# A change to a kernel

A Trainium2 kernel in raw Bass. Each change is traced through the code before it is run; then its result is given, and at the end why.

## The inputs

From the reference program:

~~~python
D_MODEL = 1024
BATCH = 1
SEQ = 512
DEPTH = 1
GLA_HEADS = 4
GLA_KEY_DIM = D_MODEL // 2
GLA_VALUE_DIM = D_MODEL
GLA_HEAD_K = GLA_KEY_DIM // GLA_HEADS
GLA_HEAD_V = GLA_VALUE_DIM // GLA_HEADS
GATE_RANK = 16
GATE_NORMALIZER = 16.0
CHUNK = 64
POOL_GROUPS = 4
POOL_WIDTH = D_MODEL // 2
POOL_GROUP_W = POOL_WIDTH // POOL_GROUPS
POOL_OUT_GROUP_W = D_MODEL // POOL_GROUPS
POOL_WINDOWS = (2, 4, 8, 16)
N_BRANCHES = 2
D_FF = -(-8 * D_MODEL // (3 * 256)) * 256
IN_WIDTH = 2 * GLA_KEY_DIM + 2 * GLA_VALUE_DIM + 2 * GATE_RANK + POOL_WIDTH + N_BRANCHES * D_MODEL
EPS = 1e-6
ATTN_HEADS = 8
ATTN_HEAD_DIM = 64
ATTN_WIDTH = ATTN_HEADS * ATTN_HEAD_DIM
DILATED_PATTERNS = ((128, 1), (512, 4), (2048, 16))
ATTN_BLOCK = 128
N_BUCKETS = 32
MAX_DISTANCE = 2048
NEG_INF = -1e30
HGRN_HEADS = 8
HGRN_KEY_DIM = 128
HGRN_VAL_DIM = 128
HGRN_FDIM = HGRN_HEADS * HGRN_KEY_DIM
HGRN_WIDTH = HGRN_HEADS * HGRN_VAL_DIM
HGRN_CHUNK = 64
_drawn_inputs = setup_inputs
def setup_inputs(seed=0):
    out = dict(first_inputs(seed))
    for name, value in second_inputs(seed + 1).items():
        if name != "x":
            out[name + "_2"] = value
    return out
def setup_inputs(seed=0):
    import zlib
    import numpy as np
    out = dict(_drawn_inputs(seed))
    spreads = {}
    factors = {'b_decay_fwd': 5.754,
     'b_decay_bwd': 5.541,
     'gla_norm': 3.584,
     'b_ada_2': 3.353,
     'norm_g_2': 2.896,
     'hgrn_onorm_g_2': 4.064,
     'hgrn_lb_2': 5.58}
    for name, (base, spread) in spreads.items():
        noise = np.random.default_rng([zlib.crc32(name.encode()), seed]).standard_normal(out[name].shape)
        drawn = base * np.exp(spread * noise) if base else spread * noise
        out[name] = __import__('jax').numpy.asarray(drawn.astype(out[name].dtype))
    for name, factor in factors.items():
        out[name] = (out[name] * factor).astype(out[name].dtype)
    return out
~~~

## The kernel

This version passes the check below. Parts that the changes do not touch are left out, as marked.

~~~python
import concourse.bass as bass
from concourse import mybir
from contextlib import ExitStack
import numpy as np
P = 128
DM = 1024
L = 512
KT = DM // P
TT = L // P
# ... lines 10 to 15 stand in the diff
D_FF = 2816
FT = D_FF // P
A_HEADS, AE = 8, 64
Q_ORDER = (3, 0, 2, 1)
AW = A_HEADS * AE
H_HEADS = 8
N_BUCKETS, MAX_DISTANCE = 32, 2048
# ... lines 23 to 28 left out
C_LR = 3072
C_U = C_LR + 2 * RANK
# ... lines 31 to 37 left out
U_LR, U_HEAD, U_C, U_POOL, U_BR, U_OUT = 0, 1, 17, 23, 24, 28
# ... lines 39 to 83 left out
def build(nc, inp, out):
# ... lines 85 to 89 left out
    def at(name, kb, shape, dt=f32):
        return nc.alloc_sbuf_tensor_at(name, shape, dt, offset=BASE + int(kb * KB))
    raw = at("raw", 0, [P, 2, 16 * P])
    whi = at("whi", 16, [P, 2, 16 * P], f32r)
    wlo = at("wlo", 32, [P, 2, 16 * P], f32r)
    hhi = at("hhi", 48, [P, KT, L], f32r)
    hlo = at("hlo", 64, [P, KT, L], f32r)
# ... lines 97 to 118 left out
    A0 = 101.5
    mid_col = small[:, 0:8]
    silu_c = small[:, 8:16]
    g2_col = small[:, 16:24]
    xnat = at("xnat", A0 + 16, [P, TT, DM])
    grow = at("grow", A0 + 33, [KT, P])
    vrow = at("vrow", A0 + 32, [P, P])
# ... lines 126 to 139 stand in the diff
    gr = at("gr", A0 + 54, [P, 2, L])
    qe, ke = at("qe", A0 + 58, [P, 2, L]), at("ke", A0 + 62, [P, 2, L])
    kd = at("kd", A0 + 66, [P, 2, L])
    ex = at("ex", A0 + 70, [P, 3, L])
    kdT = at("kdT", A0 + 76, [P, 2, TT, P])
    ga_sc = at("ga_sc", A0 + 80, [P, TT, P])
# ... lines 146 to 189 left out
    with ctx:
        acc = [ctx.enter_context(nc.psum_tensor(f"acc{b}", [P, L], f32)) for b in range(4)]
        M = [ctx.enter_context(nc.psum_tensor(f"mid{b}", [P, L], f32)) for b in range(4)]
        def sem(name):
            return ctx.enter_context(nc.semaphore(name))
        s_acc_free = [sem(f"acc_free{b}") for b in range(4)]
        s_unit_in = [sem(f"unit_in{b}") for b in range(2)]
        s_ada_in = [sem(f"ada_in{b}") for b in range(2)]
        s_a_out = sem("a_out")
        s_a_tr = sem("a_tr")
        s_acc_full = sem("acc_full")
# ... lines 201 to 222 left out
        s_apv = sem("apv")
# ... lines 224 to 234 left out
        s_der = sem("der")
# ... lines 236 to 242 left out
        s_gfin = sem("gfin")
# ... lines 244 to 264 left out
        s_h_out = sem("h_out")
        s_h_rs = sem("h_rs")
# ... lines 267 to 277 left out
        s_kd_tr = sem("kd_tr")
        s_kv = sem("kv")
        s_la = sem("la")
        s_la_abs = sem("la_abs")
        s_la_exp = sem("la_exp")
        s_la_ln = sem("la_ln")
        s_la_min = sem("la_min")
        s_lb = sem("lb")
        s_logit = sem("logit")
        s_mask_src = sem("mask_src")
        s_masks = sem("masks")
        s_merge2 = sem("merge2")
        s_merge_hi = sem("merge_hi")
        s_merge_lo = sem("merge_lo")
        s_merged = sem("merged")
        s_mod = sem("mod")
        s_n_hi = sem("n_hi")
        s_n_lo = sem("n_lo")
# ... lines 296 to 298 left out
        s_norm_lo = sem("norm_lo")
# ... lines 300 to 323 left out
        s_unit_hi = sem("unit_hi")
        s_unit_lo = sem("unit_lo")
# ... lines 326 to 330 left out
        s_wup_in = sem("wup_in")
        s_xT = sem("xT")
        s_x_back = sem("x_back")
        s_x_in = [sem(f"x_in{t}") for t in range(TT)]
# ... lines 335 to 341 left out
        def later(n):
            return not isinstance(n, int) or n > 0
# ... lines 344 to 349 left out
        def cols(t, k):
            return t[:, ds(k, 1), :].rearrange("p a n -> p (a n)") if not isinstance(k, int) else t[:, k, :]
        def col(t, k):
            return t[:, ds(k, 1)] if not isinstance(k, int) else t[:, k:k + 1]
        def vtile(v):
            return v.rearrange("p (a b) -> p a b", b=P)
        def used_before(u, lin=None):
            if isinstance(u, int) and lin is None:
                return first_tile(u - 1) if u >= 2 else 0
            return lin
        def split_hi(act, u, slot, n=16 * P, lin=None):
            act.wait_ge(s_unit_in[slot], unit_count(u, slot))
            if later(used_before(u, lin)):
                act.wait_ge(s_acc_full, used_before(u, lin))
            nc.scalar.activation(whi[:, slot, 0:n], raw[:, slot, 0:n], ACT.Copy).then_inc(s_unit_hi, 1)
        def split_lo(pool, u, slot, n=16 * P):
            pool.wait_ge(s_unit_hi, u + 1)
            nc.gpsimd.tensor_tensor(wlo[:, slot, 0:n], raw[:, slot, 0:n], whi[:, slot, 0:n].bitcast(f32),
                                    ALU.subtract).then_inc(s_unit_lo, 1)
        def unit_count(u, slot):
            return 32 * (u // 2 + 1) if isinstance(u, int) else (u - slot) * 16 + 32
        def raw_free(sp, u):
            if later(u - 1):
                sp.wait_ge(s_unit_lo, u - 1)
        def pe_tile(bank, slot, j, nk, ncol, xh, xl):
            for k in range(nk):
                h = whi[:, slot, k * ncol + j * P:k * ncol + (j + 1) * P]
                lo = wlo[:, slot, k * ncol + j * P:k * ncol + (j + 1) * P]
                nc.tensor.matmul(acc[bank][:, :], h, xh[:, k, :], start=(k == 0), stop=False)
                nc.tensor.matmul(acc[bank][:, :], h, xl[:, k, :], start=False, stop=False)
                last = nc.tensor.matmul(acc[bank][:, :], lo, xh[:, k, :], start=False, stop=(k == nk - 1))
            last.then_inc(s_acc_full, 1)
        def pe_part(bank, slot, j, k0, k1):
            for k in range(k0, k1):
                ws = slice(k * 2 * P + j * P, k * 2 * P + (j + 1) * P)
                nc.tensor.matmul(acc[bank][:, :], whi[:, slot, ws], hhi[:, k, :], start=(k == 0), stop=False)
                nc.tensor.matmul(acc[bank][:, :], whi[:, slot, ws], hlo[:, k, :], start=False, stop=False)
                last = nc.tensor.matmul(acc[bank][:, :], wlo[:, slot, ws], hhi[:, k, :], start=False,
                                        stop=(k == KT - 1))
            if k1 == KT:
                last.then_inc(s_acc_full, 1)
        def pe_values(bank, slot, pair, xh, xl):
            for t in (2 * pair, 2 * pair + 1):
                o = acc[bank][:, (t % 2) * DV:(t % 2 + 1) * DV]
                for k in range(KT):
                    h, lo = whi[:, slot, k * DV:(k + 1) * DV], wlo[:, slot, k * DV:(k + 1) * DV]
                    xs = slice(t * P, (t + 1) * P)
# ... lines 397 to 399 left out
            last.then_inc(s_acc_full, 1)
        def kview(w, c0, n):
            return w.rearrange("(k p) n -> p k n", p=P)[:, :, ds(c0, n)]
        def rawk(slot, nk, ncol, j0=0, n=None):
            return raw[:, slot, 0:nk * ncol].rearrange("p (k n) -> p k n", k=nk)[:, :, j0:j0 + (n or ncol)]
        def TL(u0, c, per=0, i=0):
            t = first_tile(u0) + c
            if isinstance(i, int):
                t += per * i
                return t % 4, t + 1, t // 4
            return t % 4, t + 1 + i * per, t // 4 + i * (per // 4)
        def moved(u0, c, per=0, i=0):
            b, _, free = TL(u0, c, per, i)
            return s_acc_free[b], free + 1
        w_in, w_in2 = inp["w_in"][0], inp["w_in_2"][0]
        w_fin, w_fout = inp["w_ffn_in"][0], inp["w_ffn_out"][0]
# ... lines 416 to 422 left out
        def row_load(eng, name, r):
            v = inp[name]
# ... lines 425 to 429 left out
        def _(sp):
            def load(u, slot, src, nk=KT, ncol=2 * P):
                raw_free(sp, u)
                sp.dma_start(rawk(slot, nk, ncol), src).then_inc(s_unit_in[slot], 32)
            def load_pair(u, slot, w, ca, cb):
                raw_free(sp, u)
                sp.dma_start(rawk(slot, KT, 2 * P, 0, P), kview(w, ca, P)).then_inc(s_unit_in[slot], 16)
                sp.dma_start(rawk(slot, KT, 2 * P, P, P), kview(w, cb, P)).then_inc(s_unit_in[slot], 16)
            xn = inp["x"][0].rearrange("(t p) d -> t p d", p=P)
# ... lines 439 to 445 stand in the diff
            def head_loads(h, u):
                load_pair(u, 1, w_in, C_Q + h * DK, C_K + h * DK)
                load(u + 1, 0, kview(w_in, C_GA + h * 256, 256))
                load(u + 2, 1, kview(w_in, C_V + h * DV, 256))
                load(u + 3, 0, kview(w_in, C_R + h * DV, 256))
            head_loads(0, 1)
            with sp.Fori(1, GLA_HEADS) as h:
                head_loads(h, h * 4 + 1)
            for j in range(2):
                load(U_C + j, (U_C + j) % 2, kview(w_in, C_U + j * 256, 256))
            for j in range(4):
                load(U_C + 2 + j, (U_C + j) % 2, kview(w_in, C_GB + j * 256, 256))
            load(U_POOL, U_POOL % 2, inp["w_pool_group"][0].rearrange("g p n -> p g n"), nk=NG)
            for j in range(4):
                load(U_BR + j, j % 2, kview(inp["w_branch_gla"][0], j * 256, 256))
            sp.wait_ge(s_o_lo, KT)
            for t in range(TT):
                sp.dma_start(xnat[:, t, :], xn[t]).then_inc(s_x_back, 16)
            for j in range(4):
                load(U_OUT + j, j % 2, kview(inp["w_out"][0], j * 256, 256))
            def ada_load(n, slot):
                if later(n - 1):
                    sp.wait_ge(s_ada_used, n - 1)
                sp.dma_start(ada[:, slot, :, :], kview(inp["w_ada_2"][0], n * P, P)).then_inc(s_ada_in[slot], 16)
            for j in range(2):
                load_pair(U_FIN + j, j, w_fin, j * P, j * P + D_FF)
            sp.wait_ge(*moved(U_OUT, KT - 1))
            for j in range(2):
                ada_load(j, j)
            with sp.Fori(1, FT // 2) as i:
# ... lines 476 to 478 left out
            def ffn_out_load(i, j):
                u, half = U_FOUT + j + i * 4, FT // 2
                raw_free(sp, u)
                src = w_fout[(j % 2) * half * P:(j % 2 + 1) * half * P, :]
                sp.dma_start(rawk(j % 2, half, P), kview(src, i * 256 + (j // 2) * P, P))\
                    .then_inc(s_unit_in[j % 2], 32)
# ... lines 485 to 497 left out
            sp.wait_ge(s_norm_lo, nth(2) + KT)
            sp.wait_ge(s_bias_out, 16)
# ... lines 500 to 513 left out
            for t in (0, 2, 1, 3):
                if t < 2:
                    sp.wait_ge(s_y_dve, t + 1)
                else:
                    sp.wait_ge(s_y_act, t - 1)
                sp.dma_start(out[0, t * P:(t + 1) * P, :], ynat[:, t, :]).then_inc(s_y_out, 16)
            sp.wait_ge(s_y_out, 16 * TT)
        @block.scalar
        def _(act):
            A = nc.scalar.activation
            LN_EXP = "natural_log_exp_and_others"
            act.dma_start(grow[:, :], inp["norm_mix"][0].rearrange("(r p) -> r p", p=P)).then_inc(s_gain_in, 16)
# ... lines 526 to 529 left out
            def norm_rs(n):
# ... lines 531 to 534 left out
                A(nrs[:, :], nrs[:, :], ACT.Exp, scale=-0.5).then_inc(s_norm_rs, 1)
            def norm_hi(n, split, shift=False):
                for k in range(KT):
# ... lines 538 to 540 left out
                    if shift:
                        A(hhi[:, k, :], nht[:, k % 2, :], ACT.Identity, bias=mod[:, k:k + 1])\
                            .then_inc(s_norm_hi, 1)
                    else:
                        A(hhi[:, k, :], nht[:, k % 2, :], ACT.Copy).then_inc(s_norm_hi, 1)
            nc.scalar.preload_act_table_set(LN_EXP)
            act.wait_ge(s_eps, 1)
            for t in range(TT):
                act.wait_ge(s_x_in[t], 16)
# ... lines 550 to 552 left out
                  accum_out=xss[:, t:t + 1]).then_inc(s_x_rms, 1)
                act.wait_ge(s_x_rms, 3 * t + 1)
                A(xrs[:, t:t + 1], xss[:, t:t + 1], ACT.Ln, bias=eps_col[:, :], scale=1.0 / DM).then_inc(s_x_rms, 1)
                act.wait_ge(s_x_rms, 3 * t + 2)
                A(xrs[:, t:t + 1], xrs[:, t:t + 1], ACT.Exp, scale=-0.5).then_inc(s_x_rms, 1)
                if t == 0:
# ... lines 559 to 565 stand in the diff
                    .then_inc(s_norm_hi, 1)
# ... lines 567 to 573 stand in the diff
            A(brow[:, 0:L], M[3][0:A_HEADS, :], ACT.Copy).then_inc(s_bias_row, 1)
            A(brow[:, L:BW], M[2][0:A_HEADS, 0:BW - L], ACT.Copy).then_inc(s_bias_row, 1)
# ... lines 576 to 583 stand in the diff
                    act.wait_ge(s_la, i - 1)
                t = lt[:, 0, i % 2, :]
                A(t, M[i % 4][:, :], ACT.Abs, bias=vcol[:, R_BF + i:R_BF + i + 1]).then_inc(s_la_abs, 1)
                act.wait_ge(s_la_abs, i + 1)
                A(t, t, ACT.Exp, scale=-1.0).then_inc(s_la_exp, 1)
                act.wait_ge(s_la_exp, i + 1)
                A(t, t, ACT.Ln, bias=1.0).then_inc(s_la_ln, 1)
            act.wait_ge(s_bias_row, 2)
            act.dma_start(bias_dram, brow[:, :]).then_inc(s_bias_out, 16)
# ... lines 593 to 605 stand in the diff
                    act.wait_ge(s_acc_full, full)
                    A(cols(sig_ga, h * 2 + c), acc[b][:, :], ACT.Sigmoid).then_inc(s_acc_free[b], 1)
            def head_evict_v(h):
                for c in range(2):
                    b, full, _ = TL(U_HEAD, 4 + c, 8, h)
                    act.wait_ge(s_acc_full, full)
                    act.wait_ge(s_bias_out, 16)
                    A(gv[:, 2 * c:2 * c + 2, :].rearrange("p t v -> p (t v)"), acc[b][:, :], ACT.Copy)\
                        .then_inc(s_acc_free[b], 1)
            def head_evict_r(h):
                for c in range(2):
                    b, full, _ = TL(U_HEAD, 6 + c, 8, h)
                    act.wait_ge(s_acc_full, full)
                    if later(h):
                        act.wait_ge(s_gfin, h * 2 + 1)
                    A(gr[:, c, :], acc[b][:, :], ACT.Sigmoid).then_inc(s_r_sig, 1)
            def derive(h):
                for d in range(2):
# ... lines 624 to 626 left out
                    if later(h * 6 + 3 * d):
                        act.wait_ge(s_der, h * 6 + 3 * d)
                    A(ex[:, 0, :], b, ACT.Exp, scale=1.0 / 16).then_inc(s_gex, 1)
                    A(ex[:, 1, :], b, ACT.Exp, scale=-1.0 / 16).then_inc(s_gex, 1)
                    A(dec[:, d, :], last, ACT.Exp, scale=1.0 / 16).then_inc(s_gdec, 1)
                    act.wait_ge(s_gdf, h * 2 + d + 1)
                    A(ex[:, 2, :], ex[:, 2, :], ACT.Exp, scale=1.0 / 16).then_inc(s_gex, 1)
            def gla_kdT(g):
                for d in range(2):
                    act.wait_ge(s_kd_tr, g * 2 + d + 1)
                    A(kdT[:, d, :, :].rearrange("p t k -> p (t k)"), M[d][:, :], ACT.Copy).then_inc(s_kdT, 1)
# ... lines 638 to 641 left out
            def gla_rs(g):
                nc.scalar.preload_act_table_set(LN_EXP)
                act.wait_ge(s_gsum, g + 1)
                A(ex[:, 2, :], M[2][:, :], ACT.Ln, bias=eps_col[:, :]).then_inc(s_gln, 1)
                act.wait_ge(s_gln, g + 1)
                A(ex[:, 2, :], ex[:, 2, :], ACT.Exp, scale=-0.5).then_inc(s_grs, 1)
# ... lines 648 to 654 stand in the diff
            head_split(0, 3)
            head_evict_r(0)
            derive(0)
            with act.Fori(1, GLA_HEADS) as h:
                g = h - 1
                head_split(h, 0)
                head_evict_qk(h)
# ... lines 662 to 672 left out
            for j in range(2):
                split_hi(act, U_C + j + 1, (U_C + j + 1) % 2)
                for c in range(2):
                    b, full, _ = TL(U_C, 2 * j + c)
                    act.wait_ge(s_acc_full, full)
                    act.wait_ge(s_upad_zero, 1)
                    A(upad[:, 2 * j + c, PAD:PAD + L], acc[b][:, :], ACT.Copy).then_inc(s_acc_free[b], 1)
                if j == 0:
                    gla_kdT(g)
            for j in range(4):
                split_hi(act, U_C + 3 + j, (U_C + 3 + j) % 2, 4 * 2 * P if j == 3 else 16 * P)
# ... lines 684 to 687 left out
                if j == 2:
                    for m in range(NG):
                        act.wait_ge(s_gfin, 2 * GLA_HEADS + 1)
                        act.wait_ge(s_pooled, m + 1)
                        A(phi[:, m, :], upad[:, m, PAD:PAD + L], ACT.Copy).then_inc(s_p_hi, 1)
                for c in range(2):
                    b, full, _ = TL(U_C, 4 + 2 * j + c)
                    act.wait_ge(s_acc_full, full)
                    act.wait_ge(s_der, 6 * GLA_HEADS)
                    A(gbm[:, 2 * j + c, :], acc[b][:, :], ACT.Sigmoid).then_inc(s_acc_free[b], 1)
            split_hi(act, U_BR, U_BR % 2)
            act.wait_ge(s_acc_full, first_tile(U_POOL))
            for k in range(KT):
                act.wait_ge(s_gfin, 2 * GLA_HEADS + 1)
                A(hhi[:, k, :], o_all[:, k, :], ACT.Copy).then_inc(s_o_hi, 1)
            for j in range(4):
                split_hi(act, U_BR + j + 1, (U_BR + j + 1) % 2)
                for c in range(2):
                    k = 2 * j + c
                    act.wait_ge(s_merged, k + 1)
                    A(mhi[:, k, :], sig_ga[:, k, :], ACT.Copy).then_inc(s_merge_hi, 1)
            act.wait_ge(s_merge_lo, KT)
            for j in range(4):
                for k in (2 * j, 2 * j + 1):
                    act.wait_ge(s_x_tr, k + 1)
                    A(xres[:, k, :], M[k % 4][:, :], ACT.Copy).then_inc(s_x_res, 1)
# ... lines 714 to 720 left out
            def ffn_tile(i, j):
                b, full, _ = TL(U_FIN, 2 * j, 4, i)
                act.wait_ge(s_acc_full, full)
                A(fsg[:, j, :], acc[b][:, :], ACT.Sigmoid).then_inc(s_f_sig, 1)
                bu, _, free = TL(U_FIN, 2 * j + 1, 4, i)
                act.wait_ge(s_acc_free[bu], free + 1)
                A(cols(ahi, i * 2 + j), faa[:, j, :], ACT.Copy).then_inc(s_f_hi, 1)
# ... lines 728 to 736 left out
            with act.Fori(0, 4) as i:
                for j in range(4):
                    v = U_FOUT + 1 + j
                    split_hi(act, v + i * 4, v % 2, FT // 2 * P if j < 3 else 16 * P, lin=first_tile(v - 1) + i * 4)
                    if j % 2:
# ... lines 742 to 746 left out
                        A(fsg[:, 1, :], cols(xres, k), ACT.Square, scale=col(vcol, k + R_NFIN)).then_inc(s_mid_sq, 1)
# ... lines 748 to 755 left out
            A(nsq[:, 1, :], nsq[:, 1, :], ACT.Exp, scale=-0.5).then_inc(s_mid_step, 1)
# ... lines 757 to 759 left out
            def att_copy(i, c, dst, scale=1.0):
                b, full, _ = TL(U_ATT, c, 4, i)
                act.wait_ge(s_acc_full, full)
                A(dst[:, :], acc[b][:, :], ACT.Copy, scale=scale).then_inc(s_acc_free[b], 1)
# ... lines 764 to 768 left out
            def att_evict1(i):
# ... lines 770 to 772 left out
                b, full, _ = TL(U_ATT, 3, 4, i)
                act.wait_ge(s_acc_full, full)
                if later(i):
                    act.wait_ge(s_a_out, i + 1)
                A(az[:, :], acc[b][:, :], ACT.Sigmoid).then_inc(s_az_sig, 1)
            def att_vt(g):
                act.wait_ge(s_av_tr, g + 1)
                A(avt[:, :, :].rearrange("p t v -> p (t v)"), M[1][:, :], ACT.Copy).then_inc(s_avt, 1)
# ... lines 781 to 787 left out
            def att_pt(g):
                if later(g):
                    act.wait_ge(s_apv, g + 1)
# ... lines 791 to 818 left out
            def hg_evict_f(h):
                b, full, _ = TL(U_HG, 1, 4, h)
                act.wait_ge(s_acc_full, full)
                if later(h):
                    act.wait_ge(s_h_b, h)
                A(hf[:, :], acc[b][:, :], ACT.Sigmoid).then_inc(s_acc_free[b], 1)
            def hg_evict_q(h):
                b, full, _ = TL(U_HG, 0, 4, h)
                act.wait_ge(s_acc_full, full)
# ... lines 828 to 832 left out
            def hg_evict_i(g):
                b, full, _ = TL(U_HG, 2, 4, g)
                act.wait_ge(s_acc_full, full)
                if not later(g):
                    act.wait_ge(s_av_tr, A_HEADS // 2)
                A(hi_[:, :], acc[b][:, :], ACT.Copy).then_inc(s_acc_free[b], 1)
            def hg_evict_z(g):
                b, full, _ = TL(U_HG, 3, 4, g)
                act.wait_ge(s_acc_full, full)
                if later(g):
                    act.wait_ge(s_h_out, g + 1)
                else:
                    act.wait_ge(s_a_out, A_HEADS // 2 + 1)
# ... lines 846 to 862 left out
            def hg_copies(g):
                act.wait_ge(s_h_itr, g + 1)
                A(hit[:, :, :].rearrange("p t v -> p (t v)"), M[0][:, :], ACT.Copy).then_inc(s_h_cp, 1)
                act.wait_ge(s_h_ktr, g + 1)
                A(hkT[:, :, :].rearrange("p t k -> p (t k)"), M[1][:, :], ACT.Copy).then_inc(s_h_cp, 1)
# ... lines 868 to 870 left out
            def hg_rs(g):
# ... lines 872 to 874 left out
                A(hrs[:, :], hrs[:, :], ACT.Exp, scale=-0.5).then_inc(s_h_rs, 1)
# ... lines 876 to 882 left out
            def gate_evict(k):
                b, full, _ = TL(U_G2, k)
                act.wait_ge(s_acc_full, full)
                A((sga if k < KT else sgb)[:, k % KT, :], acc[b][:, :], ACT.Sigmoid).then_inc(s_acc_free[b], 1)
# ... lines 887 to 916 left out
            for j in range(2, 8):
                split_hi(act, U_G2 + j + 1, (j + 1) % 2)
# ... lines 919 to 922 left out
                if j == 5:
                    act.wait_ge(s_h_out, H_HEADS + 1)
                    for k in range(AW // P):
                        A(oahi[:, k, :], oa[:, k, :], ACT.Copy).then_inc(s_oa_hi, 1)
            for k in range(KT):
                A(hhi[:, k, :], ob[:, k, :], ACT.Copy).then_inc(s_ob_hi, 1)
            for u in range(U_BA, U_OUT2):
                split_hi(act, u + 1, (u + 1) % 2)
                if u >= U_BB:
                    for c in range(2):
                        k = 2 * (u - U_BB) + c
                        act.wait_ge(s_merge2, k + 1)
                        A(nhi[:, k, :], sgb[:, k, :], ACT.Copy).then_inc(s_n_hi, 1)
            def out_tile(k):
                act.wait_ge(*moved(U_OUT2, k))
                norm_square(2, k)
                A(yT[:, k, :], xres[:, k, :], ACT.Copy, scale=vcol[:, R_FG + k:R_FG + k + 1]).then_inc(s_yT, 1)
            for u in range(U_OUT2, U_END - 1):
                split_hi(act, u + 1, (u + 1) % 2)
# ... lines 942 to 949 left out
            A(xrs, xss, ACT.Exp, scale=-0.5).then_inc(s_norm_rs, 1)
            act.wait_ge(s_norm_rs, 3)
            act.wait_ge(s_y_nat, KT)
            for t in (2, 3):
                A(ynat[:, t, :], ynat[:, t, :], ACT.Copy, scale=xrs[:, t:t + 1]).then_inc(s_y_act, 1)
        @block.vector
        def _(dve):
# ... lines 957 to 963 stand in the diff
            V.memset(one_col[:, :], 1.0).then_inc(s_means, 1)
            for t, width in ((mean_dm, DM), (mean_dv, DV), (mean_p, P)):
                V.memset(t[:, :], 1.0 / width).then_inc(s_means, 1)
            V.memset(rst[:, :], 1.0).then_inc(s_rst, 1)
            dve.wait_ge(s_rst, 1)
            V.memset(rst[:, :].rearrange("p (n c) -> p n c", c=CHUNK)[:, :, 0], 0.0).then_inc(s_rst, 1)
# ... lines 970 to 978 left out
            def norm_split(n, g, rs=nrs, shift=False):
                def low(k):
                    dve.wait_ge(s_norm_hi, nth(n + 1) + k + 1)
                    h = hhi[:, k, :].bitcast(f32)
                    if shift:
                        V.scalar_tensor_tensor(hlo[:, k, :], nht[:, k % 2, :], mod[:, k:k + 1], h, ALU.add,
                                               ALU.subtract).then_inc(s_norm_lo, 1)
                    else:
                        V.tensor_tensor(hlo[:, k, :], nht[:, k % 2, :], h, ALU.subtract).then_inc(s_norm_lo, 1)
                for k in range(KT):
                    if k > 1:
                        dve.wait_ge(s_norm_lo, nth(n + 1) + k - 1)
# ... lines 991 to 999 left out
            for k in range(KT):
                dve.wait_ge(s_norm_hi, k + 1)
                V.scalar_tensor_tensor(hlo[:, k, :], x_bank(k)[:, :], vcol[:, R_NM + k:R_NM + k + 1],
                                       hhi[:, k, :].bitcast(f32), ALU.mult, ALU.subtract).then_inc(s_norm_lo, 1)
# ... lines 1004 to 1032 left out
            def gla_derive(h):
                dve.wait_ge(*moved(U_HEAD, 0, 8, h))
                dve.wait_ge(*moved(U_HEAD, 1, 8, h))
                dve.wait_ge(s_b_ready, 8)
                for d in range(2):
# ... lines 1038 to 1040 left out
                    if later(h * 6 + 3 * d):
                        dve.wait_ge(s_der, h * 6 + 3 * d)
# ... lines 1043 to 1045 left out
                    V.tensor_tensor(qe[:, d, :], gq[:, :], ex[:, 0, :], ALU.mult).then_inc(s_der, 1)
                    dve.wait_ge(s_gex, h * 6 + 3 * d + 2)
                    V.tensor_tensor(ke[:, d, :], gk[:, :], ex[:, 1, :], ALU.mult).then_inc(s_der, 1)
                    dve.wait_ge(s_gex, h * 6 + 3 * d + 3)
                    V.tensor_tensor(kd[:, d, :], gk[:, :], ex[:, 2, :], ALU.mult).then_inc(s_der, 1)
            def head_r(h):
                for c in range(2):
                    b, _, _ = TL(U_HEAD, 6 + c, 8, h)
                    dve.wait_ge(s_r_sig, h * 2 + c + 1)
                    V.tensor_tensor(gr[:, c, :], gr[:, c, :], acc[b][:, :], ALU.mult).then_inc(s_acc_free[b], 1)
# ... lines 1056 to 1081 left out
            def gla_final(g):
# ... lines 1083 to 1086 left out
                for j in range(2):
                    b, _, free = TL(U_HEAD, 6 + j, 8, g)
                    dve.wait_ge(s_gt, g * 2 + j + 1)
                    dve.wait_ge(s_acc_free[b], free + 1)
                    V.tensor_tensor(cols(o_all, g * 2 + j), ex[:, j, :], gr[:, j, :], ALU.mult)\
                        .then_inc(s_gfin, 1)
# ... lines 1093 to 1106 left out
            for m, w in enumerate(POOL_WINDOWS):
# ... lines 1108 to 1115 left out
                while step < w:
                    n -= step
                    dst = (ptmp, ptmp2)[flip][:, 0:n]
                    V.tensor_tensor(dst, src[:, 0:n], src[:, step:step + n], ALU.add).then_inc(s_pool_add, 1)
# ... lines 1120 to 1137 left out
            dve.wait_ge(s_gfin, 2 * GLA_HEADS + 1)
# ... lines 1139 to 1145 left out
            for k in range(KT):
                b, full, free = TL(U_POOL, k)
                dve.wait_ge(s_acc_full, full)
                dve.wait_ge(*moved(U_C, 4 + k))
                V.scalar_tensor_tensor(gbm[:, k, :], acc[b][:, :], vcol[:, R_PS + k:R_PS + k + 1], gbm[:, k, :],
                                       ALU.mult, ALU.mult).then_inc(s_acc_free[b], 1)
# ... lines 1152 to 1154 left out
            for k in range(KT):
                b, full, free = TL(U_BR, k)
                dve.wait_ge(s_acc_full, full)
                V.tensor_tensor(sig_ga[:, k, :], sig_ga[:, k, :], acc[b][:, :], ALU.mult)\
                    .then_inc(s_acc_free[b], 1)
                dve.wait_ge(s_acc_free[b], free + 1)
# ... lines 1161 to 1165 left out
            for k in range(KT):
                b, full, free = TL(U_OUT, k)
                dve.wait_ge(s_acc_full, full)
                dve.wait_ge(s_x_res, k + 1)
                V.tensor_tensor(xres[:, k, :], xres[:, k, :], acc[b][:, :], ALU.add).then_inc(s_acc_free[b], 1)
# ... lines 1171 to 1173 left out
            def ada_tile(n, slot):
                w = ada[:, slot, :, :]
                dve.wait_ge(s_ada_in[slot], (n - slot) * 8 + 16)
# ... lines 1177 to 1185 left out
            with dve.Fori(0, FT // 2) as i:
                for j in range(2):
                    ada_tile(i * 2 + j, j)
                    bg, _, gfree = TL(U_FIN, 2 * j, 4, i)
# ... lines 1190 to 1204 left out
            def ffn_out(i):
                for j in range(4):
                    b, full, _ = TL(U_FOUT, j, 4, i)
# ... lines 1208 to 1266 left out
            def att_out(g):
                dve.wait_ge(s_apv, g + 2)
                b, _, free = TL(U_ATT, 3, 4, g)
                dve.wait_ge(s_acc_free[b], free + 1)
                V.tensor_tensor(cols(oa, g), az[:, :], M[2][:, :], ALU.mult).then_inc(s_a_out, 1)
            def att_z(i):
                b, _, _ = TL(U_ATT, 3, 4, i)
                dve.wait_ge(s_az_sig, i + 1)
                V.tensor_tensor(az[:, :], az[:, :], acc[b][:, :], ALU.mult).then_inc(s_acc_free[b], 1)
# ... lines 1276 to 1287 left out
            def hg_gate(dst, sigmoid, c, h):
                b, _, _ = TL(U_HG, c, 4, h)
                dve.wait_ge(sigmoid, h + 1)
                V.tensor_tensor(dst[:, :], dst[:, :], acc[b][:, :], ALU.mult).then_inc(s_acc_free[b], 1)
# ... lines 1292 to 1359 left out
            def hg_final(g):
                dve.wait_ge(s_h_rs, g + 2)
# ... lines 1362 to 1364 left out
                b, _, free = TL(U_HG, 3, 4, g)
                dve.wait_ge(s_acc_free[b], free + 1)
                V.tensor_tensor(cols(ob, g), hsq[:, :], hz[:, :], ALU.mult).then_inc(s_h_out, 1)
# ... lines 1368 to 1387 left out
            for k in range(KT):
                dve.wait_ge(s_ob_hi, k + 1)
                V.tensor_tensor(hlo[:, k, :], ob[:, k, :], hhi[:, k, :].bitcast(f32), ALU.subtract)\
                    .then_inc(s_ob_lo, 1)
            for k in range(KT):
                b, full, _ = TL(U_BA, k)
                dve.wait_ge(s_acc_full, full)
                dve.wait_ge(*moved(U_G2, k))
                V.tensor_tensor(sga[:, k, :], sga[:, k, :], acc[b][:, :], ALU.mult).then_inc(s_acc_free[b], 1)
            for k in range(KT):
                b, full, free = TL(U_BB, k)
                dve.wait_ge(s_acc_full, full)
                dve.wait_ge(*moved(U_G2, KT + k))
                V.tensor_tensor(sgb[:, k, :], sgb[:, k, :], acc[b][:, :], ALU.mult).then_inc(s_acc_free[b], 1)
                dve.wait_ge(s_acc_free[b], free + 1)
# ... lines 1403 to 1413 left out
            for k in range(KT):
                for m in {4: (0, 1), 5: (2,), 6: (3,), 7: (4, 5)}.get(k, ()):
                    y_evict(m)
                b, full, _ = TL(U_OUT2, k)
                dve.wait_ge(s_acc_full, full)
                V.scalar_tensor_tensor(xres[:, k, :], acc[b][:, :], mod[:, 2 * KT + k:2 * KT + k + 1], xres[:, k, :],
                                       ALU.mult, ALU.add).then_inc(s_acc_free[b], 1)
# ... lines 1421 to 1426 left out
                V.tensor_scalar(ynat[:, t, :], ynat[:, t, :], xrs[:, t:t + 1], None, ALU.mult).then_inc(s_y_dve, 1)
        @block.gpsimd
        def _(pool):
            nc.gpsimd.memset(vrow[:, :], 0.0).then_inc(s_vrow_zero, 1)
            nc.gpsimd.memset(wup[:, :, :], 0.0).then_inc(s_vrow_zero, 1)
            nc.gpsimd.memset(relb[:, :], 1.0).then_inc(s_vrow_zero, 1)
# ... lines 1433 to 1445 stand in the diff
            nc.gpsimd.tensor_copy(masks[:, :, :], mask_src[:, :, :]).then_inc(s_masks, 1)
            with pool.Fori(1, (U_POOL - 1) // 2) as i:
                split_lo(pool, i * 2 + 1, 1)
                split_lo(pool, i * 2 + 2, 0)
            split_lo(pool, U_POOL, 1, 4 * 2 * P)
            for start, end, n in ((U_BR, U_FOUT, 16 * P), (U_FOUT, U_ATT, FT // 2 * P), (U_ATT, U_END, 16 * P)):
                with pool.Fori(0, (end - start) // 2) as i:
                    split_lo(pool, i * 2 + start, 0, n)
                    split_lo(pool, i * 2 + start + 1, 1, n)
        @block.tensor
        def _(pe):
            mm = nc.tensor.matmul
            def tile(u0, c, slot, j, per=0, i=0, nk=KT, ncol=2 * P, xh=hhi, xl=hlo):
                b, _, free = TL(u0, c, per, i)
                if later(free):
                    pe.wait_ge(s_acc_free[b], free)
                pe_tile(b, slot, j, nk, ncol, xh, xl)
            def unit_as_ready(u0, slot, ready, base, per=2, xh=hhi, xl=hlo, nk=KT):
                banks = []
                for j in range(per):
                    b, _, free = TL(u0, j)
                    pe.wait_ge(s_acc_free[b], free)
                    banks.append(b)
                for k in range(nk):
                    pe.wait_ge(ready, base + k + 1)
                    for j, b in enumerate(banks):
                        o, js = acc[b][:, :], slice((k * per + j) * P, (k * per + j + 1) * P)
                        mm(o, whi[:, slot, js], xh[:, k, :], start=(k == 0), stop=False)
                        mm(o, whi[:, slot, js], xl[:, k, :], start=False, stop=False)
                        last = mm(o, wlo[:, slot, js], xh[:, k, :], start=False, stop=(k == nk - 1))
                        if k == nk - 1:
                            last.then_inc(s_acc_full, 1)
            def units(u0, n, xh=hhi, xl=hlo, nk=KT, ncol=2 * P, ready=None, base=0):
                per = ncol // P
                for m in range(n):
                    pe.wait_ge(s_unit_lo, u0 + m + 1)
                    if m == 0 and ready is not None:
                        unit_as_ready(u0, u0 % 2, ready, base, per, xh, xl, nk)
                        continue
                    for j in range(per):
                        tile(u0, per * m + j, (u0 + m) % 2, j, nk=nk, ncol=ncol, xh=xh, xl=xl)
            def norm_mean(n):
                pe.wait_ge(s_means, 4)
                pe.wait_ge(s_norm_acc, nth(n) + KT)
                if n == 1:
                    pe.wait_ge(s_mid_step, 1)
                    mm(M[1][:, :], mean_dm[:, :], fsg[:, 0, :], start=True, stop=True).then_inc(s_mid_sum, 1)
                    mm(M[3][:, :], mean_dm[:, :], faa[:, 0, :], start=True, stop=True).then_inc(s_norm_sum, 1)
                else:
                    mm(M[3][:, :], mean_dm[:, :], nacc[:, :], start=True, stop=True).then_inc(s_norm_sum, 1)
# ... lines 1496 to 1498 left out
            for t in range(TT):
                pe.wait_ge(s_x_n, t + 1)
                for k in range(KT):
                    if t == 0 and k == 4:
                        pe.wait_ge(s_gain, 1)
                    last = nc.tensor.transpose(x_bank(k)[:, t * P:(t + 1) * P], xnat[:, t, k * P:(k + 1) * P],
# ... lines 1505 to 1518 stand in the diff
            pe.wait_ge(s_bias_src, 32)
            mm(M[3][0:A_HEADS, :], relb[0:N_BUCKETS + 1, :], hot[:, 0:L], start=True, stop=True)\
                .then_inc(s_bias_mm, 1)
# ... lines 1522 to 1528 stand in the diff
                if i == 4:
                    pe.wait_ge(s_unit_lo, U_HEAD + 1)
                    head_tiles(0, 0, 0)
                    head_tiles(0, 1, 1)
                if i == 1:
                    pe.wait_ge(s_vcol, 1)
# ... lines 1535 to 1538 left out
                mm(M[i % 4][:, :], wup[:, i // 4, (i % 4) * P:(i % 4 + 1) * P], lrT[:, :], start=True, stop=True)\
                    .then_inc(s_up_mm, 1)
            def gla_scores(g):
                for d in range(2):
                    pe.wait_ge(s_der, g * 6 + 3 * d + 3)
                    if d == 0:
                        pe.wait_ge(s_gfin, g * 2 + 1)
# ... lines 1546 to 1549 left out
                    for t in range(TT):
                        ts = slice(t * P, (t + 1) * P)
                        last = mm(M[2 + d][:, ts], ke[:, d, ts], qe[:, d, ts], start=True, stop=True)
                    last.then_inc(s_gsc, 1)
            def gla_kv(g):
                pe.wait_ge(s_kdT, g * 2 + 2)
                pe.wait_ge(s_gmask, g * 3 + 3)
                pe.wait_ge(*moved(U_HEAD, 4, 8, g))
                pe.wait_ge(*moved(U_HEAD, 5, 8, g))
                for s in range(NCH - 1):
                    for d in range(2):
                        n = s if d == 0 else NCH - 1 - s
                        rows = slice(n % 2 * CHUNK, (n % 2 + 1) * CHUNK)
                        if s >= 2:
                            pe.wait_ge(s_gst, g * 14 + 2 * (s - 2) + d + 1)
                        mm(M[2 * d + s % 2][:, 0:DV], kdT[rows, d, n // 2, :], gv[rows, n // 2, :],
                           start=True, stop=True).then_inc(s_kv, 1)
            def gla_out(g):
                pe.wait_ge(s_gst, g * 14 + 14)
                for j in range(2):
                    js = slice(j * P, (j + 1) * P)
                    for t in range(TT):
                        mm(M[j][:, t * P:(t + 1) * P], gv[:, t, js], ga_sc[:, t, :], start=(t == 0), stop=False,
                           skip_group_check=True)
# ... lines 1574 to 1576 left out
                    for n in range(NCH - 1):
                        last = mm(M[j][:, n * CHUNK:(n + 1) * CHUNK], st[:, 1, NCH - 2 - n, js],
                                  qe[:, 1, n * CHUNK:(n + 1) * CHUNK], start=False, stop=(n == NCH - 2),
                                  skip_group_check=True)
                    last.then_inc(s_go, 1)
            def gla_sum(g):
                pe.wait_ge(s_gsq_sum, g + 1)
                mm(M[2][:, :], mean_dv[:, :], ex[:, 0, :], start=True, stop=True).then_inc(s_gsum, 1)
            def head_values(h, c):
                b, _, free = TL(U_HEAD, 4 + c, 8, h)
                if later(free):
                    pe.wait_ge(s_acc_free[b], free)
                pe_values(b, 1, c, hhi, hlo)
            def head_iteration(h, gla):
                g = h - 1
                if gla:
                    pe.wait_ge(s_unit_lo, h * 4 + U_HEAD + 1)
# ... lines 1594 to 1596 left out
                pe.wait_ge(s_unit_lo, h * 4 + U_HEAD + 2)
# ... lines 1598 to 1601 left out
                pe.wait_ge(s_unit_lo, h * 4 + U_HEAD + 3)
# ... lines 1603 to 1606 left out
                pe.wait_ge(s_unit_lo, h * 4 + U_HEAD + 4)
# ... lines 1608 to 1617 left out
            pe.wait_ge(s_unit_lo, U_C + 1 + 1)
# ... lines 1619 to 1621 left out
            for m in range(2, 6):
                pe.wait_ge(s_unit_lo, U_C + m + 1)
# ... lines 1624 to 1629 left out
            pe.wait_ge(s_unit_lo, U_POOL + 1)
            for gr_ in range(NG):
                pe.wait_ge(s_p_lo, gr_ + 1)
                for j in range(2):
                    b, _, free = TL(U_POOL, 2 * gr_ + j)
                    if later(free):
                        pe.wait_ge(s_acc_free[b], free)
# ... lines 1637 to 1639 left out
                    mm(acc[b][:, :], wlo[:, 1, ws], phi[:, gr_, :], start=False, stop=True)\
                        .then_inc(s_acc_full, 1)
            units(U_BR, 4, ready=s_o_lo)
            pe.wait_ge(s_x_back, 16 * TT)
            pe.wait_ge(s_gfin, 2 * GLA_HEADS + 1)
# ... lines 1645 to 1653 left out
            def ada_tile(n, slot):
                pe.wait_ge(s_ada_sum, n + 1)
                mm(M[2][:, ds(n, 1)], ada[:, slot, 0, :], one_col[:, :], start=True, stop=True,
                   skip_group_check=True).then_inc(s_ada_used, 1)
            norm_mean(0)
            def gate_up(i, j):
                pe.wait_ge(s_unit_lo, i * 2 + U_FIN + j + 1)
# ... lines 1661 to 1669 left out
            def ffn_out(i, j):
                half = FT // 2
                ks = slice(j % 2 * half, (j % 2 + 1) * half)
                pe.wait_ge(s_unit_lo, i * 4 + U_FOUT + j + 1)
# ... lines 1674 to 1684 left out
            def tile_part(c, slot, j, i, k0, k1):
                b, _, free = TL(U_ATT, c, 4, i)
                if k0 == 0:
                    pe.wait_ge(s_acc_free[b], free)
                pe_part(b, slot, j, k0, k1)
            def att_scores(g, first, end):
# ... lines 1691 to 1693 left out
                for m in range(first, end):
                    q = Q_ORDER[m]
                    for a in range(2):
                        b, c0 = score_bank(q, a)
                        r = slice(a * AE, (a + 1) * AE)
                        if q == 0 and a == 0:
                            pe.wait_ge(s_a_out, g + 1)
# ... lines 1701 to 1724 left out
            def att_pv(g):
# ... lines 1726 to 1732 left out
                last.then_inc(s_apv, 1)
            def att_iteration(i):
                g = i - 1
                pe.wait_ge(s_unit_lo, i * 2 + U_ATT + 1)
# ... lines 1737 to 1793 left out
            def hg_out(g):
# ... lines 1795 to 1797 left out
                for t in range(TT):
                    mm(M[2][:, t * P:(t + 1) * P], hit[:, t, :], hsc[:, t, :], start=(t == 0), stop=False,
                       skip_group_check=True)
# ... lines 1801 to 1857 left out
            for t in range(TT):
                last = mm(M[3][:, t:t + 1], nacc[:, t * P:(t + 1) * P], mean_dm[:, 0:1], start=True, stop=True,
                          skip_group_check=True)
# ... lines 1861 to 1880 left out
~~~

## The check

Each version is built for the chip and then run in the instruction-level simulator with its race detector on. The run must end, and the outputs must be finite and agree with the reference within bounds. A version can fail by a data race, a semaphore race, a deadlock, NaN or inf, wrong values, a read of memory that it has not written, or a refusal by the build. The simulator fills memory that was never written with NaN and refuses most reads of bytes that still belong to an earlier tile.

## Change 1, to the kernel above

~~~diff
--- before.py
+++ after.py
@@ -10,6 +10,7 @@
 GLA_HEADS, DK, DV, CHUNK = 4, 128, 256, 64
 NCH = L // CHUNK
 RANK = 16
+LR = 2 * RANK
 POOL_WINDOWS = (2, 4, 8, 16)
 NG = len(POOL_WINDOWS)
 PAD = 8
@@ -126,14 +127,15 @@
     hot = at("hot", A0 + 34, [N_BUCKETS + 1, BW])
     brow = at("brow", A0 + 37, [A_HEADS, BW])
     mask_src = at("mask_src", A0 + 88, [P, LEVELS + 3, P])
-    wup = at("wup", A0 + 40, [2 * RANK, 2, L])
+    wup = at("wup", A0 + 40, [P, 2, L])
     nsq = at("nsq", A0, [P, 2, L])
     nacc = at("nacc", A0 + 4, [P, L])
     nrs = at("nrs", A0 + 6, [P, L])
     nht = at("nht", A0 + 8, [P, 2, L])
     b_all = at("b_all", A0, [P, 8, L])
     o_all = at("o_all", A0 + 16, [P, KT, L])
-    lrT = at("lrT", A0 + 44, [2 * RANK, L])
+    wlr = at("wlr", A0 + 58, [P, KT, LR])
+    lrT = at("lrT", A0 + 44, [P, L])
     gq, gk = at("gq", A0 + 32, [P, L]), at("gk", A0 + 34, [P, L])
     lt = at("lt", A0 + 46, [P, 2, 2, L])
     gv = at("gv", A0 + 36, [P, TT, DV])
@@ -439,7 +441,7 @@
             sp.dma_start(ident[:, :], inp["ident"]).then_inc(s_id_in, 16)
             for t in range(TT):
                 sp.dma_start(xnat[:, t, :], xn[t]).then_inc(s_x_in[t], 16)
-            load(0, 0, kview(w_in, C_LR, P), ncol=P)
+            sp.dma_start(wlr[:, :, :], kview(w_in, C_LR, LR)).then_inc(s_unit_in[0], 32)
             sp.wait_ge(s_vrow_zero, 3)
             for name, r in ROWS:
                 row_load(sp, name, r)
@@ -559,7 +561,6 @@
                     act.wait_ge(s_gain_mm, 1)
                     A(vcol[:, R_NM:R_NM + KT], M[0][:, 0:KT], ACT.Copy).then_inc(s_gain, 1)
             act.wait_ge(s_gain, 1)
-            split_hi(act, 0, 0, KT * P)
             for k in range(KT):
                 act.wait_ge(s_xT, k + 1)
                 A(hhi[:, k, :], x_bank(k)[:, :], ACT.Identity, scale=vcol[:, R_NM + k:R_NM + k + 1])\
@@ -567,7 +568,7 @@
             split_hi(act, 1, 1)
             b, full, _ = TL(U_LR, 0)
             act.wait_ge(s_acc_full, full)
-            A(lrT[:, :], acc[b][0:2 * RANK, :], ACT.Copy).then_inc(s_acc_free[b], 1)
+            A(lrT[:, :], acc[b][:, :], ACT.Copy).then_inc(s_acc_free[b], 1)
             act.wait_ge(s_vcol_mm, 1)
             A(vcol[:, KT:P], M[1][:, KT:P], ACT.Copy).then_inc(s_vcol, 1)
             act.wait_ge(s_bias_mm, 2)
@@ -576,8 +577,16 @@
             split_hi(act, 2, 0)
             nc.scalar.preload_act_table_set(LN_EXP)
             act.wait_ge(s_vcol, 1)
+            def head_evict_qk(h):
+                for c, dst, sc in ((0, gq, DK ** -0.5), (1, gk, 1.0)):
+                    b, full, _ = TL(U_HEAD, c, 8, h)
+                    act.wait_ge(s_acc_full, full)
+                    if later(h):
+                        act.wait_ge(s_der, h * 6)
+                    A(dst[:, :], acc[b][:, :], ACT.Copy, scale=sc).then_inc(s_acc_free[b], 1)
             for i in range(8):
                 if i == 6:
+                    head_evict_qk(0)
                     split_hi(act, 3, 1)
                 act.wait_ge(s_up_mm, i + 1)
                 if i > 1:
@@ -593,13 +602,6 @@
             act.wait_ge(s_lb, 3)
             A(lbt[:, 3:5, :], lbt[:, 3:5, :], ACT.Exp).then_inc(s_lb, 1)
             A(small[:, 24:32], vcol[:, R_C:R_C + KT], ACT.Sigmoid).then_inc(s_csig, 1)
-            def head_evict_qk(h):
-                for c, dst, sc in ((0, gq, DK ** -0.5), (1, gk, 1.0)):
-                    b, full, _ = TL(U_HEAD, c, 8, h)
-                    act.wait_ge(s_acc_full, full)
-                    if later(h):
-                        act.wait_ge(s_der, h * 6)
-                    A(dst[:, :], acc[b][:, :], ACT.Copy, scale=sc).then_inc(s_acc_free[b], 1)
             def head_evict_ga(h):
                 for c in range(2):
                     b, full, _ = TL(U_HEAD, 2 + c, 8, h)
@@ -648,7 +650,6 @@
             def head_split(h, j):
                 v = U_HEAD + 1 + j
                 split_hi(act, v + h * 4, v % 2, lin=first_tile(v - 1) + h * 8)
-            head_evict_qk(0)
             head_evict_ga(0)
             head_split(0, 2)
             head_evict_v(0)
@@ -957,7 +958,7 @@
             V = nc.vector
             def hold(a=0):
                 V.memset(tick[:, a * 6:a * 6 + 1], 0.0)
-            for n, started in enumerate((s_gfin, s_a_out, s_apv, s_h_out, s_h_rs)):
+            for n, started in enumerate((s_gfin, s_a_out, s_apv, s_h_out, s_h_rs, s_unit_hi, s_unit_lo)):
                 V.memset(tick[:, n + 1:n + 2], 0.0).then_inc(started, 1)
             V.memset(eps_col[:, :], EPS).then_inc(s_eps, 1)
             V.memset(eps2_col[:, :], EPS * EPS).then_inc(s_eps, 1)
@@ -1433,13 +1434,14 @@
             pool.wait_ge(s_vrow_zero, 3)
             pool.dma_start(relb[0:N_BUCKETS, :], inp["rel_bias_2"]).then_inc(s_bias_src, 16)
             pool.dma_start(hot[:, :], inp["hot"]).then_inc(s_bias_src, 16)
+            for c in range(P // LR):
+                pool.dma_start(wup[c * LR:c * LR + RANK, 0, :], inp["w_decay_up_fwd"][0]).then_inc(s_wup_in, 16)
+                pool.dma_start(wup[c * LR + RANK:(c + 1) * LR, 1, :], inp["w_decay_up_bwd"][0]).then_inc(s_wup_in, 16)
+            pool.wait_ge(s_x_in[TT - 1], 16)
             pool.dma_start(mask_src[:, :, :], inp["masks"]).then_inc(s_mask_src, 16)
             e = inp["edge"]
             pool.dma_start(edge[:, :, :].rearrange("p g c -> p (g c)"),
                           bass.AP(tensor=e.tensor, offset=0, ap=[[0, P], [1, NG * 2 * PAD]])).then_inc(s_edge_in, 16)
-            pool.dma_start(wup[0:RANK, 0, :], inp["w_decay_up_fwd"][0]).then_inc(s_wup_in, 16)
-            pool.dma_start(wup[RANK:2 * RANK, 1, :], inp["w_decay_up_bwd"][0]).then_inc(s_wup_in, 16)
-            split_lo(pool, 0, 0, KT * P)
             split_lo(pool, 1, 1)
             split_lo(pool, 2, 0)
             pool.wait_ge(s_mask_src, 16)
@@ -1505,14 +1507,16 @@
                                                ident[:, :])
                     if t == TT - 1:
                         last.then_inc(s_xT, 1)
-            pe.wait_ge(s_unit_lo, 0 + 1)
+            pe.wait_ge(s_unit_in[0], 32)
             b, _, _ = TL(U_LR, 0)
-            for k in range(KT):
-                pe.wait_ge(s_norm_lo, k + 1)
-                ks = slice(k * P, (k + 1) * P)
-                mm(acc[b][:, :], whi[:, 0, ks], hhi[:, k, :], start=(k == 0), stop=False)
-                mm(acc[b][:, :], whi[:, 0, ks], hlo[:, k, :], start=False, stop=False)
-                last = mm(acc[b][:, :], wlo[:, 0, ks], hhi[:, k, :], start=False, stop=(k == KT - 1))
+            strips = P // LR
+            for m in range(KT // strips):
+                pe.wait_ge(s_norm_lo, (m + 1) * strips)
+                for h in (hhi, hlo):
+                    for c in range(strips):
+                        k = m * strips + c
+                        last = mm(acc[b][c * LR:(c + 1) * LR, :], wlr[:, k, :], h[:, k, :].bitcast(f32),
+                                  start=(m == 0 and h is hhi), stop=(m == 1 and h is hlo), skip_group_check=True)
             last.then_inc(s_acc_full, 1)
             pe.wait_ge(s_rows_in, 12 * 16)
             nc.tensor.transpose(M[1][:, 0:P], vrow[:, :], ident[:, :]).then_inc(s_vcol_mm, 1)
@@ -1522,7 +1526,7 @@
             mm(M[2][0:A_HEADS, 0:BW - L], relb[0:N_BUCKETS + 1, :], hot[:, L:BW], start=True, stop=True)\
                 .then_inc(s_bias_mm, 1)
             pe.wait_ge(*moved(U_LR, 0))
-            pe.wait_ge(s_wup_in, 32)
+            pe.wait_ge(s_wup_in, 2 * (P // LR) * 16)
             def head_tiles(h, c, j):
                 tile(U_HEAD, c, (1 + c // 2) % 2, j, 8, h)
             for i in range(8):
~~~

### Trace

1. The diff, in order.
 - `LR = 32` is added. `wup` becomes [P,2,L] at A0+40, `lrT` becomes [P,L] at A0+44, and `wlr` [P,8,32] is new at A0+58.
 - SP: `load(0, 0, ...)` into `raw` becomes a DMA into `wlr`, +32 on `s_unit_in[0]`.
 - ACT: `split_hi(act, 0, 0, ...)` is removed, `lrT` copies all 128 rows, and `head_evict_qk(0)` moves to i == 6 of the decay loop.
 - DVE: the seeding loop gains `s_unit_hi` and `s_unit_lo`, with `tick` columns 6 and 7.
 - Pool: eight `wup` DMAs, a wait on `s_x_in[3]`, and `split_lo(pool, 0, ...)` is removed.
 - PE: four 32-column strips into one acc bank, a wait on `s_unit_in[0]`, and a `s_wup_in` wait of 128.

2. Space. `wlr` takes 8*32*4 = 1024 bytes, A0+58 to A0+59, inside `qe` (A0+58 to A0+62). `qe` is first written in `gla_derive`, after `dve.wait_ge(*moved(U_HEAD, 0, 8, h))`. Those head tiles follow the strip matmuls on PE, which complete in order. `wup` still takes 4 KiB per partition and `lrT` 2 KiB; only partitions grow. `gr` ends at A0+58, so the neighbours shown do not overlap.

3. The arithmetic of the strips. KT = 8 and strips = 4, so m = 0 takes k = 0..3 and m = 1 takes k = 4..7. Strip c sums k = c and k = c+4 into rows 32c..32c+31. `start` is true for m = 0 with `hhi` once per strip. By the Trainium skill's PSUM page a first matmul clears bits in its bank only over the 32-partition quadrants it writes, so the four groups do not clear one another. `hlo` with m = 0 accumulates. The waits `s_norm_lo` >= 4 and >= 8 cover both halves, since `hlo` k is computed from `hhi` k. The full-width `wlr` in fp32 replaces hi and lo weights.

4. The up projection. `wup[:, i // 4, ...]` is now 128 rows. Rows 32c..32c+15 of plane 0 hold the forward weights, rows 32c+16..32c+31 of plane 1 the backward ones, and the rest is the zero of the memset, which Pool waits for with `s_vrow_zero` 3. Contracting 128 rows adds the four partial sums. Eight DMAs of 16 give 128, and PE waits 2*4*16 = 128. Values agree.

5. Seeds of `s_unit_hi` and `s_unit_lo`. Previously unit 0 gave the first count of each. Now DVE gives it. `split_lo(pool, 1, 1)` waits for `s_unit_hi` >= 2: DVE 1 plus ACT's unit 1. Could ACT's units 1 and 2 meet it without DVE? ACT first waits `s_eps` 1, which a later DVE memset raises, so the seed precedes every ACT increment. Pool's first `s_unit_lo` increment follows that wait, so it is also ordered after the seed; the two seeds stand before `s_eps` on the same queue. The counts close. The shape of `tick` is left out; column 7 cannot be checked.

6. The moved eviction. PE runs `head_tiles(0, 0, 0)` and `head_tiles(0, 1, 1)` at i == 4, before up matmul 4, and needs `s_unit_lo` >= 2, that is Pool's unit 1. ACT's `split_hi(act, 1, 1)` is earlier in its queue, so there is no cycle. `gq` covers A0+32 to A0+34, over `vrow` and `grow`; ACT has already waited for `s_gain_mm` and `s_vcol_mm`. `gk` covers A0+34 to A0+36, over `hot`; `act.wait_ge(s_bias_mm, 2)` comes earlier. `brow` starts at A0+37 and is not touched.

7. Pool's delayed `mask_src` DMA waits for 16 on `s_x_in[3]`, which SP issues unconditionally. No cycle arises: SP's x loads come before its `s_vrow_zero` wait.

8. The wait with the removed block. Formerly unit 0 went DMA, `s_unit_in[0]` >= 32, split_hi, split_lo, then `s_unit_lo` = 1. That chain is gone. What does `s_unit_lo` >= 1 prove now? Only that DVE ran a memset.
 SP trips: the `wlr` DMA is issued (+32 on `s_unit_in[0]`); then `s_vrow_zero` 3; then row loads; then `head_loads(0, 1)`. Unit 1 in slot 1: `raw_free` with u-1 = 0 does not wait. Unit 2 in slot 0: `raw_free` waits `s_unit_lo` >= 1, met by the DVE seed. It then issues `sp.dma_start(rawk(...), src).then_inc(s_unit_in[0], 32)`. Unit 3 waits for 2 and is stopped until Pool's unit 1.
 So unit 2's load can be in flight with the `wlr` load, both on `s_unit_in[0]`, total 64.

9. Does anything order the two? The body of `row_load` is partly left out; nothing printed makes SP wait for `wlr`. The issue order on SP does not help: the Trainium skill's DMA page says completion is not FIFO per issuing engine, and warns that two in-flight DMAs sharing one semaphore can satisfy a wait before the earlier one has landed. PE's new `pe.wait_ge(s_unit_in[0], 32)` can thus be met by any mix of the two DMAs' increments.

10. The other waiters. ACT's `split_hi(act, 2, 0)` waits `unit_count(2, 0)` = 32*(1+1) = 64, the full total of both, which is sound. For unit 4, `raw_free` needs `s_unit_lo` >= 3, after unit 2's split, so later loads are ordered. Only PE's wait of 32 is ambiguous. In slot 1, the pair's two DMAs of 16 are awaited at their full 32, which is sound.

11. Consequence. If the wait passes early, PE reads `wlr` before all its bytes land. That is a data race on `wlr` as well, but it derives from the semaphore: a wait met by increments of two unordered DMAs. The overlap does not depend on a rare schedule, since the seed arrives at kernel start and SP has nothing to stop it.

12. Weighing. Strips, seeds, eviction and space close on printed lines. The fault that stays open is PE's wait for 32 on `s_unit_in[0]` while unit 2's load may add to the same semaphore. The forecast is that the race detector reports a semaphore race there, with a data race on `wlr` as second choice.

Verdict before the run: it fails with a semaphore race (chance of passing: 12 in 100).

### Result

The version failed with a semaphore race.

~~~text
SemaphoreRace: PE (I-3582) waits for semaphore $104 unit_in0 >= 32, which can be met by SP (I-158) (incremented it to 32) and also by SP (I-175) (incremented it to 64): on hardware the wait may pass after either.
~~~

## Trying a fix

Steps 8 to 10 found this fault. PE (I-3582) is the `pe.wait_ge(s_unit_in[0], 32)` of the strips; SP (I-158) is the `wlr` DMA, which raised unit_in0 to 32, and SP (I-175) unit 2's load, which raised it to 64. SP must see `wlr` landed before it issues unit 2's load.

~~~diff
--- before.py
+++ after.py
@@ -448,4 +448,6 @@
             def head_loads(h, u):
                 load_pair(u, 1, w_in, C_Q + h * DK, C_K + h * DK)
+                if not later(h):
+                    sp.wait_ge(s_unit_in[0], 32)
                 load(u + 1, 0, kview(w_in, C_GA + h * 256, 256))
                 load(u + 2, 1, kview(w_in, C_V + h * DV, 256))
~~~

Unit 2's increments now come after the increments that PE's 32 counts, so 32 means that `wlr` has landed. ACT's 64 for unit 2 still adds up, and `later(0)` is false, so only head 0 gains the wait. Nothing that `wlr` needs comes after the wait on SP, so no cycle arises. What remains is a second fault hidden by the first: an alias at `wlr` or the taller `wup` and `lrT` in left-out lines, or the moved eviction. Chance of passing: 80 in 100.

The patched version passed the check.

The run confirms the cure for the simulator; the patched version was not run on a chip. The added wait orders unit 2's load after `wlr` has landed, so 32 on `s_unit_in[0]` can only mean `wlr`. It gives up the overlap of `wlr` with unit 2's load and holds back what SP issues after it. The same wait before `head_loads(0, 1)` would also serve, but would hold unit 1 back too. The aliases feared in left-out lines did not show.

## Why change 1 failed

The deciding rule comes from the message and the Trainium skill's DMA page: two in-flight DMAs that share a semaphore can meet a wait before the earlier one has landed, so on a chip PE could read stale `wlr` (not run). Before the change, `s_unit_lo` reached 1 only after unit 0 had landed and been split, and `raw_free` for unit 2 waited for that 1.

The trace in hindsight. The forecast was right. Steps 8 and 9 decided it and hold. Recounted: 32 + 32 = 64, `unit_count(2, 0)` is 32*(1+1) = 64, and `s_wup_in` 2*4*16 = 128. Step 5 rested on left-out lines for the shape of `tick`, step 9 for the body of `row_load`. The first result settles the doubt of step 9: nothing in those left-out lines ordered the two loads. The patched version keeps strips, seeds, the moved eviction and the `tick` columns and passed, so the doubt of step 5 is settled too.

To carry over. When a stage is removed and its count is replaced by an early seed, check which waits used that count to hold back a later DMA, and whether a DMA still sharing a semaphore with it can now fill another's wait.
